# A change to a kernel

A Trainium2 kernel in raw Bass. Each change is traced through the code before it is run; then its result is given, and at the end why.

## The inputs

From the reference program:

~~~python
D_MODEL = 1024
BATCH = 1
SEQ = 256
DEPTH = 2
GRID_W = 64
CTX_LEN = 256
EPS = 1e-6
GLA_HEADS = 4
GLA_DV = D_MODEL // 2 // GLA_HEADS
GLA_DK = GLA_DV // 2
GLA_RANK = 16
GLA_NORMALIZER = 16.0
GLA_CHUNK = 64
CONV_CH = D_MODEL // 2
CONV_WIDTH = 31
ATT_HEAD_DIM = 128
ATT_HEADS = D_MODEL // ATT_HEAD_DIM
ATT_KV_HEADS = max(1, ATT_HEADS // 4)
ATT_BLOCK = 128
ROPE_THETA = 10000.0
MOE_GROUPS = 4
MOE_EXPERTS_PER_GROUP = 4
MOE_EXPERTS = MOE_GROUPS * MOE_EXPERTS_PER_GROUP
MOE_TOP_K = 2
MOE_HIDDEN = D_MODEL // 2
N_EVEN = (DEPTH + 1) // 2
N_ODD = DEPTH // 2
EVEN_SPLITS = [GLA_HEADS * GLA_DK, GLA_HEADS * GLA_DK, GLA_HEADS * GLA_DV, GLA_HEADS * GLA_DV,
               GLA_RANK, GLA_RANK, CONV_CH, CONV_CH]
EVEN_IN = int(sum(EVEN_SPLITS))
EVEN_MIX = GLA_HEADS * GLA_DV + CONV_CH
ODD_IN = (ATT_HEADS + 2 * ATT_KV_HEADS) * ATT_HEAD_DIM
ODD_MIX = ATT_HEADS * ATT_HEAD_DIM
kernel_name = "hybrid_gla_conv_gqa_hmoe_dit"
~~~

The reference program's inputs, by name, type and shape:

~~~text
x: float32 [1, 256, 1024]
c: float32 [1, 1024]
ctx: float32 [1, 256, 1024]
c_ctx: float32 [1024]
ada_w: float32 [2, 1024, 6144]
ada_b: float32 [2, 6144]
even_w_in: float32 [1, 1024, 2592]
even_dec_w_f: float32 [1, 16, 256]
even_dec_b_f: float32 [1, 256]
even_dec_w_b: float32 [1, 16, 256]
even_dec_b_b: float32 [1, 256]
even_gla_norm_g: float32 [1, 128]
even_conv_w: float32 [1, 31, 1, 512]
even_conv_b: float32 [1, 512]
even_conv_norm_g: float32 [1, 512]
even_conv_norm_b: float32 [1, 512]
even_w_out: float32 [1, 1024, 1024]
odd_w_in: float32 [1, 1024, 1536]
odd_q_norm_g: float32 [1, 128]
odd_k_norm_g: float32 [1, 128]
odd_w_out: float32 [1, 1024, 1024]
moe_w_group: float32 [2, 1024, 4]
moe_b_group: float32 [2, 4]
moe_w_router: float32 [2, 1024, 4, 4]
moe_b_router: float32 [2, 4, 4]
moe_w_gate: float32 [2, 16, 1024, 512]
moe_w_up: float32 [2, 16, 1024, 512]
moe_w_down: float32 [2, 16, 512, 1024]
final_norm_g: float32 [1024]
~~~

## The kernel

This version passes the check below. Parts that the changes do not touch are left out, as marked.

~~~python
from contextlib import ExitStack
import numpy as np
import concourse.bass as bass
from concourse import mybir
ALU = mybir.AluOpType
ACT = mybir.ActivationFunctionType
F32 = mybir.dt.float32
I32 = mybir.dt.int32
U32 = mybir.dt.uint32
AX_X = mybir.AxisListType.X
P = 128
D = 1024
KC = D // P
NT = 4
NLAT = 2
# ... lines 16 to 23 left out
HEADS, KV, HD = 8, 2, 128
NEXP, EPG = 16, 4
# ... lines 26 to 33 stand in the diff
NO_TOKEN = 2 * NT * P
SLOTS = 6
# ... lines 36 to 42 stand in the diff
C_END = C_SUM + NEXP + EPG
A_Q, A_K, A_V, A_R, A_U, A_MIX = 0, 1024, 2048, 4096, 6144, 6144 + NPT * 2 * SEG
A_END = A_MIX + 4096
M_H2, M_XG, M_XT, M_HID, M_HT, M_Y, M_SM = 0, 2048, 4096, 6144, 7168, 8192, 10240
O_Q, O_KV, O_QT, O_KT, O_P, O_PT, O_O = 0, 2048, 4096, 6144, 7168, 8192, 10240
ADA_GROUPS = ((0, 0, 2, (1,)), (0, 2, 4, (4,)), (1, 0, 6, (1, 4)))
def constant_table():
    t = np.zeros((P, C_END), np.float32)
    r = np.arange(P)
    same = (r[:, None] // CHUNK) == (r[None, :] // CHUNK)
# ... lines 53 to 69 left out
    for j in range(NLAT):
        t[:, C_COS + 64 * j:C_COS + 64 * j + 64] = np.cos(ang[j * P:(j + 1) * P])
        t[:, C_SIN + 64 * j:C_SIN + 64 * j + 64] = np.sin(ang[j * P:(j + 1) * P])
# ... lines 73 to 82 stand in the diff
    out = [("g", l, 0), ("u", l, 0)]
    for e in range(1, NE[l]):
# ... lines 85 to 101 left out
    at = {b: k for k, b in enumerate(freed)}
# ... lines 103 to 115 left out
    after = range(len(freed), len(freed) + 3)
    order = sorted(at, key=at.get)
    return [slot[b] for b in order] + [k % SLOTS for k in after], [nth[b] for b in order], [need[b] for b in order]
def hybrid_dit(nc, A, out):
    stream, loads, front = weight_stream()
    SLOT, NTH, NEED = ring_places(stream, loads, front)
    at = {b: i for i, b in enumerate(stream)}
    ctx = ExitStack()
    with ctx:
        def sb(name, shape, dt=F32):
            return ctx.enter_context(nc.sbuf_tensor(name, shape, dt))
        sems = {}
        def sem(name):
            if name not in sems:
                sems[name] = ctx.enter_context(nc.semaphore(name))
            return sems[name]
# ... lines 132 to 135 left out
        cst = sb("cst", [P, C_END])
        modT = sb("modT", [P, KC * 24])
        cpar = sb("cpar", [P, NPT, 35])
# ... lines 139 to 145 stand in the diff
        x = xh[:, 0:4 * D].rearrange("p (j n) -> p j n", j=NT)
        hT = xh[:, 4 * D:8 * D].rearrange("p (c n) -> p c n", c=KC)
# ... lines 148 to 151 left out
        ident = cst[:, C_ID:C_ID + P]
        ones = cst[:, C_ONE:C_ONE + P]
        eps = cst[:, C_EPS:C_EPS + 1]
        modrow = mla[:, :].rearrange("r (b n) -> r b n", b=2)
        def view(o, *dims):
            n = int(np.prod(dims))
            v = ar[:, o:o + n]
            if len(dims) == 2:
                v = v.rearrange("p (a b) -> p a b", a=dims[0])
            if len(dims) == 3:
                v = v.rearrange("p (a b c) -> p a b c", a=dims[0], b=dims[1])
            return v
# ... lines 164 to 183 left out
        att_sum = k_t
        res = view(A_U, 2, 512)
# ... lines 186 to 192 stand in the diff
        ohT = view(O_O, HEADS, 256)
        rt = view(O_PT, 4, 512)
        moff = [M_SM]
        def small(n):
            o = moff[0]
            moff[0] += n
            assert moff[0] <= A_END
            return ar[:, o:o + n]
        w_rt, r_bias = ar[:, M_XG:M_XG + KC * 32], ar[:, M_XG + KC * 32:M_XG + KC * 32 + 20]
        lg = small(NT * 20)
# ... lines 203 to 214 stand in the diff
        key_rows, key_diag = view(M_H2, 8, P), view(M_H2 + 8 * P, 8, P)
        half = 2 * NLAT * NTL
        assert half + NTL + 9 <= 2 * NT * NTL
# ... lines 218 to 222 left out
        first_hot = view(M_HID, 2, NT * CAP[0])
        key_hit = yb[:, :, 512:1024]
        posy, posy_early = sm[:, 16:24].bitcast(I32), sm[:, 8:16].bitcast(I32)
# ... lines 226 to 234 stand in the diff
        def arrived(eng, i):
            eng.wait_ge(arrival(i), 16 * NTH[i])
        def flat(i):
            return ring[:, SLOT[i], :] if SLOT[i] < SLOTS else beside[SLOT[i] - SLOTS]
        def blk(i):
            return flat(i).rearrange("p (c n) -> p c n", c=KC)
# ... lines 241 to 246 left out
        LAST = NEXP
        ATT_BANK, KET_BANK, O_BANK = ((0, 1, 2, 3), (4, 5, 6, 7)), ((4, 5), (1, 3)), ((0, 2), (4, 6))
        KV_BANK = (((4, 5), (1, 3)), ((1, 3), (5, 7)))
# ... lines 250 to 257 left out
        def wait_proj(eng, u):
# ... lines 259 to 261 left out
            elif n == 3:
                eng.wait_ge(sem("block_used"), at["ein", 0, kind] + 1)
# ... lines 264 to 267 left out
        def wait_oproj(eng, u):
            if oproj_last(u):
                eng.wait_ge(sem("block_used"), at["oin", 0, {"kv": 2, "q0": 0, "q1": 1}[OUNITS[u][0]]] + 1)
            else:
                eng.wait_ge(sem("oproj"), sum(1 for v in range(u + 1) if not oproj_last(v)))
        def wait_res(eng, l, u):
            n = NT if l == 0 else NLAT
            h, j = u // n, u % n
            if j == n - 1:
                eng.wait_ge(sem("block_used"), at["eout" if l == 0 else "oout", 0, h] + 1)
            else:
                eng.wait_ge(sem("res_ps"), (0 if l == 0 else 2 * (NT - 1)) + (n - 1) * h + j + 1)
        def wait_expert(eng, kind, l, e):
            if isinstance(e, int):
# ... lines 282 to 285 left out
                eng.wait_ge(sem("block_used"), at[kind, l, e] + 1)
            else:
                eng.wait_ge(sem("block_used"), 3 * e + (at[kind, l, 2] - 5))
# ... lines 289 to 291 left out
        def xgt_copy(l, p, k):
# ... lines 293 to 295 left out
            return (xgT[:, p, 4 * k:4 * k + 4, 0:n],
                    ps[:, 3 + k, 0:4 * n].rearrange("p (c n) -> p c n", c=4))
        Y_BANK = 3
# ... lines 299 to 304 stand in the diff
            n = (512, 256)[k]
            return yb[:, p, 512 * k:512 * k + n], ps[:, 5 + k, 0:n]
        def store_y(tile, p, done):
            to = y_rows.rearrange("(t s) n -> t s n", s=CAP[0])[tile, :, :]
            nc.scalar.dma_start(to[:, 0:768], yb[0:CAP[0], p, 0:768]).then_inc(done, 16)
            nc.scalar.dma_start(to[:, 768:D].rearrange("(g q) n -> q g n", g=3),
                                yb[CAP[0]:P, p, 0:768].rearrange("q (g n) -> q g n", g=3)).then_inc(done, 16)
# ... lines 312 to 314 left out
        GATE_BANK = {(0, 2): (0, 2), (0, 5): (5, 7), (1, 2): (5, 6), (1, 5): (7, 1)}
# ... lines 316 to 345 left out
        def _(sp):
            def src(b):
# ... lines 348 to 364 left out
            def load(i, s, wide=None):
                if NEED[i]:
                    sp.wait_ge(sem("block_used"), NEED[i])
                sp.dma_start(blk(i) if wide is None else wide, s).then_inc(arrival(i), 16)
            sp.dma_start(c_cols[:, 0, :], A["c"].rearrange("a (p c) -> p (a c)", c=KC)).then_inc(sem("c_in"), 16)
            sp.dma_start(c_cols[:, 1, :], A["c_ctx"].rearrange("(p c) -> p c", c=KC)).then_inc(sem("c_in"), 16)
            sp.dma_start(cst[:, :], A["consts"]).then_inc(sem("consts_in"), 16)
            def moe_stream(l):
                def expert_load(kind, e, to=None):
                    to = e if to is None else to
# ... lines 375 to 377 left out
                if l == 1:
                    sp.wait_ge(sem("block_used"), at["oin", 0, 1] + 1)
# ... lines 380 to 392 left out
                with sp.Fori(0, NEXP // 2 - 3) as t:
                    for kind, e in turn if l == 0 else turn[1:] + [("d", 5)]:
                        i = at[kind, l, e]
                        sp.wait_ge(sem("block_used"), NEED[i] + SLOTS * t)
# ... lines 397 to 410 left out
            def overflow_stream(l):
# ... lines 412 to 415 left out
                with sp.If(n > first):
                    with sp.Fori(first, n) as t:
                        e = sp.value_load(ov_e[:, bass.ds(t, 1)], min_val=0, max_val=NEXP - 1)
                        for k, kind in enumerate("gud"):
                            sp.wait_ge(sem("block_used"), i0 + k - SLOTS + 1)
                            sp.dma_start(flat(i0 + k), expert_src(kind, l, e))\
                              .then_inc(sem(f"ov_weights{l}"), 16)
                        sp.wait_ge(sem(f"ov_step{l}"), OV_STEPS[l] * (t - first) + OV_D)
                        sp.sem_inc(sem("waits_passed"), 1)
            for b in loads[:front]:
                load(at[b], src(b))
            for b in stream[front:at[("g", 0, 0)]]:
# ... lines 428 to 434 stand in the diff
                    sp.wait_ge(sem(f"yg_in{NT - 1}"), 32)
                load(at[b], src(b))
            moe_stream(1)
            overflow_stream(1)
            sp.wait_ge(sem("out_stored"), 16 * NLAT)
        @block.tensor
        def _(pe):
            def mm(o, l, r, start=True, stop=True):
                return nc.tensor.matmul(o, l, r, start=start, stop=stop)
            def ada_block(g, n):
# ... lines 445 to 456 left out
                m.then_inc(sem("block_used"), 1)
# ... lines 458 to 579 left out
                m.then_inc(sem("block_used" if n == 3 else "proj"), 1)
# ... lines 581 to 709 left out
                        m.then_inc(sem("block_used" if j == n_tiles - 1 else "res_ps"), 1)
                        if h == 1:
                            beside_out(l, j)
            def even_out():
# ... lines 714 to 717 left out
                for c in (4, 5, 6, 7, 0, 1, 2, 3):
# ... lines 719 to 722 left out
                    for j in range(NT):
                        m = nc.tensor.matmul(ps[:, j, :], mix[:, c, j * P:(j + 1) * P], blk(i)[:, c, :], start=(c == 4),
                                             stop=(c == 3), skip_group_check=True)
                        if c == 3:
                            m.then_inc(sem("block_used" if j == NT - 1 else "res_ps"), 1)
# ... lines 728 to 731 left out
                for j in range(NT):
# ... lines 733 to 735 left out
                    m.then_inc(sem("block_used" if j == NT - 1 else "res_ps"), 1)
                    beside_out(0, j)
            def rows_and_router(l):
# ... lines 739 to 758 left out
                if l == 1:
                    pe.wait_ge(sem("x_added"), 2 * NT + 2 * NLAT)
# ... lines 761 to 784 left out
                if l == 1:
                    pe.wait_ge(sem("h2_act"), NT + NLAT)
# ... lines 787 to 804 left out
            def do_product(l, p, up, w):
                bank = 1 if up else 0
                for c in range(KC):
                    if l == 0:
                        for g in range(3):
                            m = mm(ps[32 * g:32 * g + 32, bank, 0:3 * P], xgT[:, p, c, 32 * g:32 * g + 32],
                                   w[:, c, 0:3 * P], c == 0, c == KC - 1)
                        for g in range(3):
                            m = nc.tensor.matmul(ps[96:128, bank, g * P:(g + 1) * P], xgT[:, p, c, 32 * g:32 * g + 32],
                                                 w[:, c, 3 * P:HID], start=c == 0 and g == 0,
                                                 stop=c == KC - 1 and g == 2, skip_group_check=True)
                        continue
                    wv = w[:, c, :].rearrange("p (i k) -> p i k", k=4)
                    for g in range(2):
# ... lines 819 to 824 stand in the diff
                        return hidT[:, p, c, 32 * g:32 * g + 32]
                    for c in range(HC):
                        for g in range(3):
                            mm(ps[32 * g:32 * g + 32, 5, :], tokens(g, c), w[:, c, 0:512], c == 0, c == HC - 1)
                        for g in range(2):
                            nc.tensor.matmul(ps[96:128, 5, 256 * g:256 * g + 256], tokens(g, c), w[:, c, 768:D],
                                             start=c == 0 and g == 0, stop=c == HC - 1 and g == 1,
                                             skip_group_check=True)
                    for c in range(HC):
                        for g in range(3):
                            mm(ps[32 * g:32 * g + 32, 6, 0:256], tokens(g, c), w[:, c, 512:768], c == 0, c == HC - 1)
                        m = mm(ps[96:128, 6, 0:256], tokens(2, c), w[:, c, 768:D], c == 0, c == HC - 1)
                    return m
                for c in range(HC):
                    for h in range(2):
                        m = mm(ps[64 * h:64 * h + 64, Y_BANK, :], hidT[:, p, c % 2, 64 * (c // 2):64 * (c // 2) + 64],
                               w[:, c, h * 512:(h + 1) * 512], c == 0, c == HC - 1)
                return m
# ... lines 843 to 855 left out
            def gate_up(l, e, p, i, t, up):
                pe.wait_ge(arrival(i), 16 * NTH[i] + 16 * t)
                if not up:
                    if isinstance(e, int) and e == 0:
                        pe.wait_ge(sem("xgT_act"), l + 1)
                    if l == 0 or not (isinstance(e, int) and e == 0):
# ... lines 862 to 868 stand in the diff
                if not (isinstance(e, int) and e == 0):
                    if l == 0:
# ... lines 871 to 877 stand in the diff
                        m = nc.tensor.matmul(acc(j, h), mixw[64 * h:64 * h + 64, p, j * P:(j + 1) * P],
                                             yb[64 * h:64 * h + 64, p, 0:512], start=False, stop=True, skip_group_check=True)
                return m
            def mix_in(e, p):
                pe.wait_ge(sem("y_dve"), EB[1] + e + 1)
                do_mix(p).then_inc(sem("mixed"), 1)
            def key_spread():
                pe.wait_ge(sem("mix_src"), 2)
                pe.wait_ge(sem("hid_ready"), EB[1] + 1)
                mm(ps[:, 1, :], ones, key_diag[:, 0:4, :].rearrange("p a b -> p (a b)"))
                mm(ps[:, 3, :], ones, key_diag[:, 4:8, :].rearrange("p a b -> p (a b)")).then_inc(sem("mix_src_ps"), 1)
# ... lines 889 to 909 stand in the diff
                if l == 0:
                    first_xt()
# ... lines 912 to 919 left out
                    key_spread()
# ... lines 921 to 927 stand in the diff
                    down(l, e - 1, 1 - p, i + 2, t)
# ... lines 929 to 949 left out
            def overflow(l, n):
                i0, b = OV_PLACE[l], 1 - l
                first = 1 - l
                if l == 1:
                    pe.wait_ge(sem("mixed"), NT + NEXP)
                with pe.If(n > first):
                    if l == 0:
                        pe.wait_ge(sem("hid_ready"), NE[0])
                        pe.wait_ge(sem("y_act"), NEXP)
                        pe.wait_ge(sem("y_dve"), NEXP)
                    with pe.Fori(first, n) as k:
                        t = k - first
                        pe.wait_ge(sem(f"ov_step{l}"), OV_STEPS[l] * t + OV_XGT)
                        pe.wait_ge(sem(f"ov_weights{l}"), 48 * t + 48)
                        do_product(l, b, False, blk(i0))
                        do_product(l, b, True, blk(i0 + 1)).then_inc(sem(f"ov_step{l}"), 1)
                        pe.wait_ge(sem(f"ov_step{l}"), OV_STEPS[l] * t + OV_HIDT)
                        wd = flat(i0 + 2).rearrange("p (c n) -> p c n", c=HC)
                        do_down(l, b, wd).then_inc(sem(f"ov_step{l}"), 1)
# ... lines 969 to 982 left out
            def odd_mixer():
# ... lines 984 to 986 left out
                for u, (kind, j) in enumerate(OUNITS):
# ... lines 988 to 997 left out
                    m.then_inc(sem("block_used" if oproj_last(u) else "oproj"), 1)
# ... lines 999 to 1013 left out
                pe.wait_ge(sem("qkT_taken"), KV + NLAT)
                pe.wait_ge(sem("oproj_taken"), len(OUNITS))
                def score(u):
# ... lines 1017 to 1019 left out
                    mm(ps[:, u % 3, :], qhT[:, h, j * P:(j + 1) * P], khT[:, h // 4, :]).then_inc(sem("score_ps"), 1)
# ... lines 1021 to 1073 left out
        def _(act):
            chain = [0]
            def link(ins):
                chain[0] += 1
                ins.then_inc(sem("act_chain"), 1)
                act.wait_ge(sem("act_chain"), chain[0])
            A_ = nc.scalar.activation
            def gates(l, sections=(2, 5)):
                for s in sections:
                    for r in ((0, 1) if l == 0 else (0,)):
                        for h in range(2):
                            act.wait_ge(sem("gate_rows"), gate_unit(l, s, r, h) + 1)
                            to, bank = gb[:, gate_slot(l, s, r), h * 512:(h + 1) * 512], GATE_BANK[l, s][h]
# ... lines 1087 to 1089 left out
                            else:
                                A_(to, ps[:, bank, :], ACT.Copy).then_inc(sem("gate_taken"), 1)
            def mod_taken(g, bank):
                act.wait_ge(sem("mod_cols"), g + 1)
                o, w = MOD_AT[ADA_GROUPS[g][0], (0, 1, 0)[g]][:2]
                A_(modT[:, o:o + KC * w], ps[:, bank, 0:KC * w], ACT.Copy).then_inc(sem("mod_taken"), 1)
# ... lines 1096 to 1099 left out
            def first_norm():
# ... lines 1101 to 1107 left out
                A_(rstd[:, 0:NT], ss[:, 8:8 + NT], ACT.Sqrt).then_inc(sem("root_done"), 1)
# ... lines 1109 to 1124 left out
            def row_root(k, j):
# ... lines 1126 to 1130 left out
                A_(rstd[:, j:j + 1], ss[:, 8 + j:9 + j], ACT.Sqrt).then_inc(sem("root_done"), 1)
# ... lines 1132 to 1157 left out
            def first_xgt(l):
                act.wait_ge(sem("xgT_ps"), l + 1)
                wait_expert(act, "u", l, -2)
                A_(*xgt_copy(l, 0, 0), ACT.Copy).then_inc(sem("xgT_act"), 1)
            def silu(l, e, p):
# ... lines 1163 to 1175 stand in the diff
            def last_taken():
# ... lines 1177 to 1185 stand in the diff
                if l == 0:
                    last_taken()
# ... lines 1188 to 1196 left out
                n = act.value_load(ov_n, min_val=0, max_val=MAXOV)
                step(NEXP - 1, 1)
# ... lines 1199 to 1209 stand in the diff
                    with act.Fori(first, n) as k:
                        t = k - first
                        act.wait_ge(sem(f"ov_step{l}"), OV_STEPS[l] * t + OV_GU)
                        A_(hid[:, b, 0:hid_width(l)], ps[:, 0, 0:hid_width(l)], ACT.Silu).then_inc(sem(f"ov_step{l}"), 1)
# ... lines 1214 to 1249 left out
            def decays(pt):
                for d in range(2):
# ... lines 1252 to 1254 left out
                    A_(lastS[:, 2 * pt + d, :], end, ACT.Copy).then_inc(sem("last_ready"), 1)
# ... lines 1256 to 1269 left out
            def outputs_taken(pt):
                for hh in range(2):
                    h = 2 * pt + hh
                    act.wait_ge(sem("o_sum"), h + 1)
                    A_(mix[:, h, :], ps[:, O_BANK[pt][hh], :], ACT.Copy).then_inc(sem("o_copied"), 1)
# ... lines 1275 to 1328 left out
            def odd_mixer():
# ... lines 1330 to 1338 left out
                for u, (kind, j) in enumerate(OUNITS):
# ... lines 1340 to 1357 left out
                    elif kind != "kv" and j == NLAT - 1:
                        half = int(kind[1])
# ... lines 1360 to 1386 left out
            def query_columns(h4, j):
                act.wait_ge(sem("qkT_ps"), KV + 2 * h4 + j + 1)
                A_(qhT[:, 4 * h4:4 * h4 + 4, j * P:(j + 1) * P],
                   ps[:, 7 if h4 else 6 + j, :].rearrange("p (a b) -> p a b", a=4), ACT.Copy).then_inc(sem("qkT_taken"), 1)
# ... lines 1391 to 1397 left out
            def head_out(h):
                act.wait_ge(sem("oh_ps"), h + 1)
                A_(ohT[:, h, :], ps[:, 5 + h % 2, 0:256], ACT.Copy).then_inc(sem("oh_taken"), 1)
            for j in range(NT):
                src = A["x"] if j < NLAT else A["ctx"]
                act.dma_start(x[:, j, :], src[0, (j % 2) * P:(j % 2 + 1) * P, :]).then_inc(sem(f"x_in{j}"), 16)
            act.wait_ge(sem("c_in"), 32)
            act.wait_ge(sem("silu_zero"), 1)
            A_(silu_c[:, :, 10:12], c_cols[:, :, :].rearrange("p r c -> p c r"), ACT.Silu).then_inc(sem("silu_ready"), 1)
# ... lines 1407 to 1417 left out
            for j in range(NLAT):
                act.wait_ge(sem("sq_done"), SQBASE[3] + NLAT + j)
# ... lines 1420 to 1422 left out
                A_(rstd[:, j:j + 1], ss[:, 8 + j:9 + j], ACT.Sqrt).then_inc(sem("root_done"), 1)
# ... lines 1424 to 1427 left out
        def _(dve):
            chain = [0]
            def link(ins):
                chain[0] += 1
                ins.then_inc(sem("dve_chain"), 1)
                dve.wait_ge(sem("dve_chain"), chain[0])
            V = nc.vector
            def ada_added(g):
# ... lines 1436 to 1438 left out
                for h in range(2):
                    dve.wait_ge(sem("block_used"), ada_last(g, h) + 1)
# ... lines 1441 to 1448 left out
            def first_norm():
                dve.wait_ge(sem("sq_done"), NT)
                mean_square(NT, D, MS[0])
                for j in range(NT):
                    V.tensor_scalar(xn0[:, j, :], x[:, j, :], rstd[:, j:j + 1], None, ALU.mult).then_inc(sem("xn0_ready"), 1)
# ... lines 1454 to 1472 left out
            def combined_norm():
                def weighted(j):
                    dve.wait_ge(sem("y_scaled"), j + 1)
                    link(V.scalar_tensor_tensor(yg[j][:, 0, :], yg[j][:, 1, :], w2[:, j:j + 1], yg[j][:, 0, :],
                                                ALU.mult, ALU.add))
                def last_added(j):
                    dve.wait_ge(sem("mixed"), j + 1)
                    b = 4 + 2 * (j % 2)
                    V.tensor_tensor(yg[j][:, 0, :], yg[j][:, 0, :], ps[:, b:b + 2, :].rearrange("p a b -> p (a b)"), ALU.add)\
                        .then_inc(sem("mix_taken"), 1)
                    dve.wait_ge(sem("mix_taken"), j + 1)
                def gated(j):
                    slot = 2 + (0 if j < NLAT else 1)
# ... lines 1486 to 1516 left out
            def router(l):
# ... lines 1518 to 1561 left out
                def r12(name):
                    return R[name][:, 0:2 * n].rearrange("p (k j) -> p k j", k=2)
# ... lines 1564 to 1574 left out
                link(V.tensor_reduce(r12("ek"), r32("t12"), AX_X, ALU.add))
                V.tensor_scalar(r12("ne"), r12("ek"), -1.0, float(NEXP - 1), ALU.mult, ALU.add)
                link(V.tensor_tensor(r32("lower"), experts_row, r12("ek").unsqueeze(3).to_broadcast([P, 2, n, 16]), ALU.is_lt))
                dve.wait_ge(sem("ranks"), l + 1)
                cap = CAP[l]
# ... lines 1580 to 1586 left out
                for e in range(2 - l):
                    hot = pick if l == 1 else first_hot[:, e, :].rearrange("p (j n) -> p j n", j=NT)
# ... lines 1589 to 1595 left out
                V.tensor_reduce(r12("r12"), r32("t12"), AX_X, ALU.add)
# ... lines 1597 to 1603 left out
                link(V.tensor_tensor(ct, R["r12"][:, 0:2 * n].unsqueeze(2).to_broadcast([P, 2 * n, MAXOV]),
                                     thr.to_broadcast([P, 2 * n, MAXOV]), ALU.is_ge))
# ... lines 1606 to 1614 stand in the diff
                V.tensor_tensor(slot_hot[:, 0:2 * n, :], ps[:, 1, 384:512].unsqueeze(1).to_broadcast([P, 2 * n, P]),
                                R["sl"][:, 0:2 * n].unsqueeze(2).to_broadcast([P, 2 * n, P]), ALU.is_equal)
# ... lines 1617 to 1622 left out
                py = r12("py") if l == 0 else key_cols[:, 0:4].rearrange("p (k j) -> p k j", k=2)
# ... lines 1624 to 1632 left out
            def weights_and_overflow(l):
# ... lines 1634 to 1644 left out
                if l == 0:
                    py = R["py"].rearrange("p (k j) -> p k j", k=2)
# ... lines 1647 to 1650 left out
                    link(V.scalar_tensor_tensor(posy_early, not_now, 4096.0, R["py"], ALU.mult, ALU.add))
                    link(V.scalar_tensor_tensor(not_now, R["tile"], float(EARLY), last_w, ALU.is_lt, ALU.add))
                    V.scalar_tensor_tensor(now3[:, :, 0:2], not3[:, :, 0:2], 4096.0, py[:, :, 0:2], ALU.mult, ALU.add)
                    V.scalar_tensor_tensor(now3[:, :, 2:4], last3[:, :, 2:4], 4096.0, py[:, :, 2:4], ALU.mult, ALU.add)\
# ... lines 1655 to 1663 stand in the diff
                for d in (1, 2, 4, 8):
                    link(V.tensor_copy(b[:, 0:d], a[:, 0:d]))
                    link(V.tensor_tensor(b[:, d:16], a[:, d:16], a[:, 0:16 - d], ALU.add))
                    a, b = b, a
                link(V.tensor_copy(ov_n, a[0:1, 15:16]))
# ... lines 1669 to 1675 stand in the diff
                if l == 1:
                    link(V.tensor_copy(key_cols[:, 4:8].rearrange("p (k j) -> p k j", k=2),
                                       sm[:, 0:8].rearrange("p (k j) -> p k j", k=2)[:, :, 0:n]))
                    for b in range(2):
                        dve.wait_ge(sem(f"h2_stored{b}"), 8 * (NT + NLAT))
                    V.tensor_tensor(key_diag, ident.unsqueeze(1).to_broadcast([P, 8, P]),
                                    key_cols.unsqueeze(2).to_broadcast([P, 8, P]), ALU.mult).then_inc(sem("mix_src"), 1)
            def mix_weights(e, p):
                first = isinstance(e, int) and e < 2
                if not first:
                    dve.wait_ge(sem("mixed"), NT + e - 1)
                do_mix_weights(e, p)
            def do_mix_weights(e, p):
                col = slot_col[:, e:e + 1] if isinstance(e, int) else slot_col[:, bass.ds(e, 1)]
                V.scalar_tensor_tensor(key_hit[:, p, :], key_rows[:, 0:4, :].rearrange("p a b -> p (a b)"), col,
# ... lines 1691 to 1694 left out
            def gated_y(p):
                return V.tensor_tensor(yb[:, p, 0:512], ps[:, Y_BANK, :], gb[:, 1, 0:512], ALU.mult)
# ... lines 1697 to 1708 stand in the diff
                    for r in range(3):
                        cols = hid[32 * r:32 * r + 32, p, 0:3 * P].rearrange("s (q i c) -> s q c i", q=3, c=HC)
                        for q in range(3):
                            V.transpose(hidT[32 * q:32 * q + 32, p, :, 32 * r:32 * r + 32], cols[:, q, :, :])
                    for g in range(3):
                        m = V.transpose(hidT[96:P, p, :, 32 * g:32 * g + 32],
                                        hid[96:P, p, g * P:(g + 1) * P].rearrange("s (i c) -> s c i", c=HC))
                    return m
                for r in range(4):
                    cols = hid[32 * r:32 * r + 32, p, 0:256].rearrange("s (q i c) -> s q c i", q=4, c=2)
                    for q in range(4):
                        m = V.transpose(hidT[32 * q:32 * q + 32, p, 0:2, 32 * r:32 * r + 32], cols[:, q, :, :])
                return m
# ... lines 1722 to 1742 stand in the diff
                    gated_y(p).then_inc(sem("y_dve"), 1)
            def experts(l):
                if l == 0:
                    first_xgt()
# ... lines 1747 to 1750 left out
                if l == 1:
                    dve.wait_ge(sem("mix_src_ps"), 2)
# ... lines 1753 to 1759 stand in the diff
                    if not last:
                        rows_turned(l, e + 1, 1 - p)
# ... lines 1762 to 1782 left out
            def overflow(l, n):
                first, b = 1 - l, 1 - l
                with dve.If(n > first):
# ... lines 1786 to 1792 stand in the diff
                        dve.wait_ge(sem(f"ov_step{l}"), OV_STEPS[l] * t + OV_HID)
                        do_hidden_t(l, b).then_inc(sem(f"ov_step{l}"), 1)
                        dve.wait_ge(sem(f"ov_step{l}"), OV_STEPS[l] * t + OV_D)
                        if l == 0:
                            dve.wait_ge(sem("y_stored1"), 256)
                            V.tensor_copy(*y_copy(1, 0))
                            V.tensor_copy(*y_copy(1, 1)).then_inc(sem("ov_step0"), 1)
                        else:
                            dve.wait_ge(sem("mixed"), NT + NEXP)
                            do_mix_weights(k + NEXP, 0)
                            gated_y(0).then_inc(sem("ov_step1"), 1)
                            dve.wait_ge(sem("ov_step1"), OV_MIX * t + OV_MIX)
            def residual(l, n_tiles, base):
                for h in range(2):
# ... lines 1807 to 1872 left out
            def decayed(pt):
                for d in range(2):
                    for k, (dst, src) in enumerate(((q_t[pt], qT), (k_t[pt], kT))):
                        dve.wait_ge(sem("qk_exp"), 4 * pt + 2 * d + k + 1)
                        V.tensor_tensor(dst[:, d, :], dst[:, d, :], src[:, pt, :], ALU.mult).then_inc(sem("qk_ready"), 1)
# ... lines 1878 to 1900 left out
            def recurrence(pt):
                dve.wait_ge(sem("dec_ready"), 2 * pt + 2)
                for k in range(7):
                    for d in range(2):
# ... lines 1905 to 1907 left out
                        src = ps[:, KV_BANK[pt][d][n % 2], (n // 2) * P:(n // 2 + 1) * P]
# ... lines 1909 to 2043 left out
        def _(pool):
            chain = [0]
            def link(ins):
                chain[0] += 1
                ins.then_inc(sem("pool_chain"), 1)
                pool.wait_ge(sem("pool_chain"), chain[0])
# ... lines 2050 to 2083 left out
                    pool.wait_ge(sem("xgT_dve"), EB[l] + e - 1 - l)
# ... lines 2085 to 2102 left out
                    pool.wait_ge(sem("xgT_dve"), EB[l] + NEXP - l)
# ... lines 2104 to 2136 left out
                        pool.wait_ge(sem("block_used"), at["u" if j == 2 else "d", 0, LAST] + 1)
# ... lines 2138 to 2146 left out
            small = [(par_rows[0:31, :], A["even_conv_w"].rearrange("a w b n -> (a w b) n")),
# ... lines 2148 to 2169 left out
                    pool.wait_ge(sem("block_used"), at["u", 0, 2] + 1)
# ... lines 2171 to 2206 left out
~~~

## The check

Each version is built for the chip and then run in the instruction-level simulator with its race detector on. The run must end, and the outputs must be finite and agree with the reference within bounds. A version can fail by a data race, a semaphore race, a deadlock, NaN or inf, wrong values, a read of memory that it has not written, or a refusal by the build. The simulator fills memory that was never written with NaN and refuses most reads of bytes that still belong to an earlier tile. The race detector takes semaphore waits and drains, with what follows from them, as order. Queue order serves between TensorE's matmuls and transposes, except in the row-tile case below; on another engine it does not order a compute instruction's write after an earlier compute instruction's read, whatever the distance. It also counts as data races, when nothing orders them, two engines on one PSUM bank and 32-partition quadrant, reads included; two matmuls from different row tiles of one tiling mode into one bank and quadrant; and two Pool instructions in which different Q7 cores both read or both write the same 16 partitions, the cores being counted from each operand's start partition. A wait on an engine's compute instruction covers its earlier compute instructions. Most reads of SBUF or PSUM bytes last written under another tensor's name are refused, padding included.

## Change 1, to the kernel above

~~~diff
--- before.py
+++ after.py
@@ -26,8 +26,10 @@
 HID = 512
 HC = HID // P
 CAP = (96, 64)
-MAXOV = 10
-assert max((2 * n * P - 2) // cap for n, cap in zip((NT, NLAT), CAP)) == MAXOV
+NARROW = 32
+FULL = 2 * NT * P // (CAP[0] + NARROW + 1)
+MAXOV = 2 * FULL + (2 * NT * P - FULL * (CAP[0] + NARROW + 1) > CAP[0])
+assert MAXOV >= (2 * NLAT * P - 2) // CAP[1]
 NTL = NEXP + MAXOV + 1
 NE = (NEXP + 1, NEXP)
 EPS = 1e-6
@@ -36,7 +38,7 @@
 BW = KC * 512
 GRID_W = 64
 C_ID, C_LO, C_UP, C_ONE, C_TRI, C_COS, C_SIN = 0, 128, 256, 384, 512, 640, 768
-C_EPS, C_W4, C_E, C_OVI, C_TOK, C_SEL = 896, 897, 901, 917, 933, 937
+C_EPS, C_W4, C_E, C_TOK, C_SEL = 896, 897, 901, 917, 921
 C_ADD = C_SEL + 12
 C_THR = C_ADD + 3
 C_SUM = C_THR + 2 * MAXOV
@@ -73,10 +75,11 @@
     t[:, C_EPS] = EPS
     t[:, C_W4:C_W4 + 4] = [4, 3, 2, 1]
     t[:, C_E:C_E + NEXP] = np.arange(NEXP)
-    t[:, C_OVI:C_OVI + 16] = np.arange(16)
     t[:, C_TOK:C_TOK + NT] = r[:, None] + P * np.arange(NT)[None, :] - NO_TOKEN
     for l in range(2):
         t[:, C_THR + MAXOV * l:C_THR + MAXOV * (l + 1)] = CAP[l] * np.arange(1, MAXOV + 1)
+        if l == 0:
+            t[:, C_THR + 1:C_THR + MAXOV] -= CAP[0] - NARROW
     return t
 BESIDE = (("u", 0, 2), ("g", 1, 2), ("u", 1, 2))
 def moe_blocks(l):
@@ -139,7 +142,7 @@
         silu_c = sb("silu_c", [P, KC, 42])
         ss = sb("ss", [P, 16])
         rstd = sb("rstd", [P, 16])
-        sm = sb("sm", [P, 64])
+        sm = sb("sm", [P, 60])
         ps = ctx.enter_context(nc.psum_tensor("ps", [P, 8, 512], F32))
         h2_rows = nc.dram_tensor("h2_rows", (NT * P, D), F32, kind="Internal").ap()
         y_rows = nc.dram_tensor("y_rows", ((NEXP + MAXOV) * CAP[0], D), F32, kind="Internal").ap()
@@ -186,7 +189,7 @@
         h2s, xg, xgT = view(M_H2, 2, D), view(M_XG, 2, D), view(M_XT, 2, KC, P)
         hid, hidT, yb = view(M_HID, 2, HID), view(M_HT, 2, HC, P), view(M_Y, 2, D)
         yg = [hflat[:, 0:2048].rearrange("p (k n) -> p k n", k=2), modrow, view(M_XT, 2, D), view(M_HID, 2, D)]
-        last_mix = view(M_H2, 3, 512)
+        last_mix = view(M_H2, 512)
         q_tok, kv_tok = view(O_Q, 2, D), view(O_KV, NT, 512)
         qhT, khT = view(O_QT, HEADS, 256), view(O_KT, KV, 512)
         prob, probT = view(O_P, 2, 512), view(O_PT, 2, NT, 256)
@@ -203,12 +206,12 @@
         R = {k: small(NT * n) for k, n in dict(
             gm=1, ge=4, gx=4, gs=1, pg=1, eq=4, sc=4, mx=1, ohg=4, el=4, m1=1, oh1=4, e2=4, m2=1,
             oh2=4, dd=1, ex=1, dn=1, rd=1, M12=32, MM=20, t12=32, lower=32,
-            ek=2, r12=2, kk=2, ke=2, sl=2, ne=2, xk=2, tile=2, py=2, tmp=16).items()}
+            ek=2, r12=2, kk=2, ke=2, sl=2, ne=2, xk=2, tile=2, py=2, pb=2, tmp=16).items()}
         nov, inc, inc2 = (small(NEXP) for _ in range(3))
         cmp_c, cmp_t, ov_t = small(NEXP * MAXOV), small(2 * NT * MAXOV), small(17 * MAXOV)
         tile_hot = small(2 * NT * NTL)
         slot_hot = view(M_Y, 2 * NT, P)
-        last_hot = small(NT * CAP[0]).rearrange("p (j n) -> p j n", j=NT)
+        last_hot = small(NT * NARROW).rearrange("p (j n) -> p j n", j=NT)
         last_w, not_now = small(2 * NT), small(2 * NT)
         logitsT = view(M_Y + 2 * NT * P, 512)
         w1, w2 = sm[:, 0:4], sm[:, 4:8]
@@ -226,9 +229,9 @@
         EARLY = NEXP - 2
         idx = sm[:, 24:24 + NTL].bitcast(I32)
         idxc = sm[:, 24 + NTL:26 + NTL].bitcast(I32)
-        ov_n = sm[0:1, 53:54].bitcast(I32)
-        ov_e = sm[0:1, 54:54 + MAXOV].bitcast(I32)
-        assert 26 + NTL <= 53 and 54 + MAXOV <= 64
+        ov_n = sm[0:1, 26 + NTL:27 + NTL].bitcast(I32)
+        ov_e = small(MAXOV)[0:1, :].bitcast(I32)
+        assert 27 + NTL <= 60 and MAXOV <= NEXP
         block = ctx.enter_context(nc.Block())
         def arrival(i):
             return sem(f"block_in{min(SLOT[i], SLOTS)}")
@@ -299,6 +302,8 @@
         IDX_BANK = (0, 3)
         def acc(j, h):
             return ps[:, 4 + 2 * j + h, :]
+        def narrow(l, e):
+            return l == 0 and isinstance(e, int) and e == LAST
         def hid_width(l):
             return 3 * P if l == 0 else HID // 2
         def y_copy(p, k):
@@ -428,7 +433,7 @@
                 load(at[b], src(b))
             moe_stream(0)
             for b in stream[at[("d", 0, LAST)] + 1:at[("g", 1, 0)]]:
-                if b == ("oin", 0, 0):
+                if b == ("oin", 0, 2):
                     for p in range(2):
                         sp.wait_ge(sem(f"y_stored{p}"), 256)
                 if b == ("oout", 0, 0):
@@ -819,6 +824,18 @@
                         m = mm(ps[64 * g:64 * g + 64, bank, 0:256], xgT[:, p, c, 0:64],
                                wv[:, :, 2 * g:2 * g + 2], c == 0, c == KC - 1)
                 return m
+            def narrow_product(p, up, w):
+                for c in range(KC):
+                    for q in range(4):
+                        m = mm(ps[32 * q:32 * q + 32, int(up), 0:P], xgT[:, p, c, 0:NARROW],
+                               w[:, c, q * P:(q + 1) * P], c == 0, c == KC - 1)
+                return m
+            def narrow_down(p, w):
+                for c in range(HC):
+                    for q in range(4):
+                        m = mm(ps[32 * q:32 * q + 32, 5, 0:256], hidT[:, p, c, 0:NARROW],
+                               w[:, c, 256 * q:256 * q + 256], c == 0, c == HC - 1)
+                return m
             def do_down(l, p, w):
                 if l == 0:
                     def tokens(g, c):
@@ -862,7 +879,10 @@
                         pe.wait_ge(sem("xgT_dve"), EB[l] + e + 1 - l)
                 if not (isinstance(e, int) and e == 0 and l == 0):
                     pe.wait_ge(sem("hid_ready" if up else "silu_done"), EB[l] + e)
-                do_product(l, p, up, blk(i)).then_inc(sem("block_used"), 1)
+                if narrow(l, e):
+                    narrow_product(p, up, blk(i)).then_inc(sem("block_used"), 1)
+                else:
+                    do_product(l, p, up, blk(i)).then_inc(sem("block_used"), 1)
             def down(l, e, p, i, t):
                 pe.wait_ge(arrival(i), 16 * NTH[i] + 16 * t)
                 pe.wait_ge(sem("hidT_ready"), EB[l] + e + 1)
@@ -871,7 +891,10 @@
                         pe.wait_ge(sem("y_act"), e)
                     pe.wait_ge(sem("y_dve"), EB[l] + e)
                 wd = flat(i).rearrange("p (c n) -> p c n", c=HC)
-                do_down(l, p, wd).then_inc(sem("block_used"), 1)
+                if narrow(l, e):
+                    narrow_down(p, wd).then_inc(sem("block_used"), 1)
+                else:
+                    do_down(l, p, wd).then_inc(sem("block_used"), 1)
             def do_mix(p):
                 for j in range(NLAT):
                     for h in range(2):
@@ -889,21 +912,18 @@
             def last_turned():
                 pe.wait_ge(sem("mix_src"), 1)
                 for j in range(NT):
-                    nc.tensor.transpose(ps[0:96, 7, j * P:(j + 1) * P], last_hot[:, j, 0:96], ident)
-                    for g, b in enumerate((7, 5, 6)):
-                        m = mm(ps[96:P, b, j * P:(j + 1) * P], last_hot[:, j, 32 * g:32 * g + 32], ident)
+                    for q in range(4):
+                        m = mm(ps[32 * q:32 * q + 32, 7, j * P:(j + 1) * P], last_hot[:, j, :], ident)
                 m.then_inc(sem("mix_src_ps"), 1)
             def mix_rows(j):
                 if j == 0:
-                    pe.wait_ge(sem("y_act"), NE[0])
                     pe.wait_ge(sem("y_dve"), NE[0])
                 if j >= 2:
                     pe.wait_ge(sem("mix_taken"), j - 1)
                 b, cols = 4 + 2 * (j % 2), slice(j * P, (j + 1) * P)
-                mm(ps[:, b, :], last_mix[0:96, 0, cols], yb[0:96, 0, 0:512])
-                mm(ps[:, b + 1, 0:256], last_mix[0:96, 0, cols], yb[0:96, 0, 512:768])
-                for g in range(3):
-                    m = mm(ps[:, b + 1, 256:512], last_mix[96:P, g, cols], yb[96:P, 0, 256 * g:256 * g + 256], g == 0, g == 2)
+                for q in range(4):
+                    part = slice(32 * q, 32 * q + 32)
+                    m = mm(ps[:, b + q // 2, 256 * (q % 2):256 * (q % 2) + 256], last_mix[part, cols], yb[part, 0, 0:256])
                 m.then_inc(sem("mixed"), 1)
             def experts(l):
                 pe.wait_ge(sem("h2_act"), NT + NLAT if l else NT)
@@ -921,7 +941,7 @@
                 def step(e, p, i, t):
                     gate_up(l, e, p, i, t, False)
                     if isinstance(e, int) and e == 1:
-                        pe.wait_ge(sem("mix_src_taken"), 4 + 2 * l)
+                        pe.wait_ge(sem("mix_src_taken"), 1 + 2 * l)
                     elif l == 1:
                         mix_in(e - 2, p)
                     gate_up(l, e, p, i + 1, t, True)
@@ -1163,13 +1183,12 @@
                 wait_expert(act, "g", l, e)
                 if not (isinstance(e, int) and e < 2 and l == 0):
                     act.wait_ge(sem("hidT_ready"), EB[l] + e - 1)
-                A_(hid[:, p, 0:hid_width(l)], ps[:, 0, 0:hid_width(l)], ACT.Silu).then_inc(sem("silu_done"), 1)
+                hw = P if narrow(l, e) else hid_width(l)
+                A_(hid[:, p, 0:hw], ps[:, 0, 0:hw], ACT.Silu).then_inc(sem("silu_done"), 1)
             def y_half(e, p):
                 wait_expert(act, "d", 0, e)
                 y_free(act, e, p)
                 A_(*y_copy(p, 0), ACT.Copy).then_inc(sem("y_act"), 1)
-                if isinstance(e, int) and e == LAST:
-                    return
                 act.wait_ge(sem("y_act"), e + 1)
                 act.wait_ge(sem("y_dve"), e + 1)
                 store_y(e, p, sem(f"y_stored{p}"))
@@ -1177,9 +1196,7 @@
                 act.wait_ge(sem("mix_src_ps"), 1)
                 for b in range(2):
                     act.wait_ge(sem(f"h2_stored{b}"), 8 * NT)
-                A_(last_mix[0:96, 0, :], ps[0:96, 7, :], ACT.Copy).then_inc(sem("mix_src_taken"), 1)
-                for g, b in enumerate((7, 5, 6)):
-                    A_(last_mix[96:P, g, :], ps[96:P, b, :], ACT.Copy).then_inc(sem("mix_src_taken"), 1)
+                A_(last_mix, ps[:, 7, :], ACT.Copy).then_inc(sem("mix_src_taken"), 1)
             def experts(l):
                 first_xgt(l)
                 silu(l, 0, 0)
@@ -1199,11 +1216,7 @@
                 if l == 0:
                     step(LAST, 0)
                 overflow(l, n)
-                if l == 0:
-                    A_(rstd[:, 15:16], eps, ACT.Sqrt)
-                    y_half(LAST, 0)
-                else:
-                    A_(rstd[:, 15:16], eps, ACT.Sqrt)
+                A_(rstd[:, 15:16], eps, ACT.Sqrt)
             def overflow(l, n):
                 first, b = 1 - l, 1 - l
                 with act.If(n > first):
@@ -1606,9 +1619,13 @@
                 V.tensor_reduce(r12("xk"), r32("t12"), AX_X, ALU.add)
                 link(V.tensor_reduce(R["kk"][:, 0:2 * n], ct, AX_X, ALU.add))
                 V.scalar_tensor_tensor(r12("sl"), r12("kk"), -float(cap), r12("r12"), ALU.mult, ALU.add)
+                if l == 0:
+                    V.tensor_scalar(r12("pb"), r12("kk"), 2.0, float(CAP[0] - NARROW), ALU.is_ge, ALU.mult)
                 V.tensor_tensor(r12("ke"), r12("kk"), r12("ek"), ALU.add)
                 link(V.tensor_tensor(r12("xk"), r12("xk"), r12("ne"), ALU.add))
                 link(V.scalar_tensor_tensor(r12("xk"), r12("kk"), 0.0, r12("xk"), ALU.is_gt, ALU.mult))
+                if l == 0:
+                    V.tensor_tensor(r12("sl"), r12("sl"), r12("pb"), ALU.add)
                 link(V.tensor_tensor(r12("tile"), r12("xk"), r12("ke"), ALU.add))
                 th = tile_hot[:, 0:2 * n * NTL].rearrange("p (t k) -> p t k", t=2 * n)
                 th4 = tile_hot[:, 0:2 * n * NTL].rearrange("p (k j t) -> p k j t", k=2, t=NTL)
@@ -1655,9 +1672,9 @@
                         .then_inc(sem("positions"), 1)
                     dve.wait_ge(sem("positions"), 1)
                     link(V.tensor_tensor(last_w, last_w, sm[:, 0:2 * NT], ALU.mult))
-                    hot = slot_hot[:, :, 0:CAP[0]]
-                    link(V.tensor_tensor(hot, hot, last_w.unsqueeze(2).to_broadcast([P, 2 * NT, CAP[0]]), ALU.mult))
-                    V.tensor_tensor(last_hot, slot_hot[:, 0:NT, 0:CAP[0]], slot_hot[:, NT:2 * NT, 0:CAP[0]], ALU.add)\
+                    hot = slot_hot[:, :, 0:NARROW]
+                    link(V.tensor_tensor(hot, hot, last_w.unsqueeze(2).to_broadcast([P, 2 * NT, NARROW]), ALU.mult))
+                    V.tensor_tensor(last_hot, slot_hot[:, 0:NT, 0:NARROW], slot_hot[:, NT:2 * NT, 0:NARROW], ALU.add)\
                         .then_inc(sem("mix_src"), 1)
                 a, b = inc, inc2
                 link(V.tensor_copy(a, nov))
@@ -1669,7 +1686,7 @@
                 tv = ov_t[0:1, 0:16 * MAXOV].rearrange("p (i k) -> p i k", k=16)
                 te = ov_t[0:1, 16 * MAXOV:17 * MAXOV]
                 link(V.tensor_tensor(tv, a[0:1, :].unsqueeze(1).to_broadcast([1, MAXOV, 16]),
-                                     cst[0:1, C_OVI:C_OVI + MAXOV].unsqueeze(2).to_broadcast([1, MAXOV, 16]), ALU.is_le))
+                                     cst[0:1, C_E:C_E + MAXOV].unsqueeze(2).to_broadcast([1, MAXOV, 16]), ALU.is_le))
                 link(V.tensor_reduce(te, tv, AX_X, ALU.add))
                 link(V.tensor_scalar(te, te, float(NEXP - 1), None, ALU.min))
                 V.tensor_copy(ov_e, te).then_inc(sem("routed"), 1)
@@ -1697,12 +1714,17 @@
             def first_xgt():
                 dve.wait_ge(sem("xgT_ps"), 1)
                 V.tensor_copy(*xgt_copy(0, 0, 1)).then_inc(sem("xgT_dve"), 1)
-            def do_rows_turned(l, p):
-                for g in range(CAP[l] // 32):
+            def do_rows_turned(l, p, n):
+                for g in range(n // 32):
                     slots = slice(32 * g, 32 * g + 32)
                     for q in range(4):
                         m = V.transpose(xgT[32 * q:32 * q + 32, p, :, slots],
                                         xg[slots, p, :].rearrange("s (c q i) -> s q c i", c=KC, q=4)[:, q, :, :])
+                return m
+            def narrow_hidden_t(p):
+                for q in range(4):
+                    part = slice(32 * q, 32 * q + 32)
+                    m = V.transpose(hidT[part, p, :, 0:NARROW], hid[part, p, 0:P].rearrange("s (i c) -> s c i", c=HC))
                 return m
             def do_hidden_t(l, p):
                 if l == 0:
@@ -1722,21 +1744,25 @@
             def rows_turned(l, e, p):
                 dve.wait_ge(sem(f"xg_in{p}"), 16 * (XGB[l][p] + 1 - l * (1 - p)) + 8 * (e - p))
                 wait_expert(dve, "u", l, e - 2)
-                do_rows_turned(l, p).then_inc(sem("xgT_dve"), 1)
+                do_rows_turned(l, p, NARROW if narrow(l, e) else CAP[l]).then_inc(sem("xgT_dve"), 1)
             def hidden(l, e, p):
                 dve.wait_ge(sem("silu_done"), EB[l] + e + 1)
                 wait_expert(dve, "u", l, e)
-                hw = hid_width(l)
+                hw = P if narrow(l, e) else hid_width(l)
                 V.tensor_tensor(hid[:, p, 0:hw], hid[:, p, 0:hw], ps[:, 1, 0:hw], ALU.mult).then_inc(sem("hid_ready"), 1)
             def hidden_t(l, e, p):
                 dve.wait_ge(sem("hid_ready"), EB[l] + e + 1)
                 wait_expert(dve, "d", l, e - 2)
-                do_hidden_t(l, p).then_inc(sem("hidT_ready"), 1)
+                if narrow(l, e):
+                    narrow_hidden_t(p).then_inc(sem("hidT_ready"), 1)
+                else:
+                    do_hidden_t(l, p).then_inc(sem("hidT_ready"), 1)
             def y_half(l, e, p):
                 wait_expert(dve, "d", l, e)
                 if l == 0:
                     y_free(dve, e, p)
-                    V.tensor_copy(*y_copy(p, 1)).then_inc(sem("y_dve"), 1)
+                    to, src = (yb[:, p, 0:256], ps[:, 5, 0:256]) if narrow(l, e) else y_copy(p, 1)
+                    V.tensor_copy(to, src).then_inc(sem("y_dve"), 1)
                 else:
                     if not (isinstance(e, int) and e < 2):
                         dve.wait_ge(sem("mixed"), NT + e - 1)
@@ -1753,7 +1779,7 @@
                     for k, b in enumerate((1, 3)):
                         V.tensor_copy(key_rows[:, 4 * k:4 * k + 4, :].rearrange("p a n -> p (a n)"), ps[:, b, :])\
                             .then_inc(sem("mix_src_taken"), 1)
-                    dve.wait_ge(sem("mix_src_taken"), 6)
+                    dve.wait_ge(sem("mix_src_taken"), 3)
                 def step(e, p, last=False):
                     if l == 1:
                         mix_weights(e - 1, 1 - p)
@@ -1786,7 +1812,7 @@
                     with dve.Fori(first, n) as k:
                         t = k - first
                         dve.wait_ge(sem(f"ov_xg{l}"), 16 * t + 16)
-                        do_rows_turned(l, b).then_inc(sem(f"ov_step{l}"), 1)
+                        do_rows_turned(l, b, CAP[l]).then_inc(sem(f"ov_step{l}"), 1)
                         dve.wait_ge(sem(f"ov_step{l}"), OV_STEPS[l] * t + OV_SILU)
                         hw = hid_width(l)
                         V.tensor_tensor(hid[:, b, 0:hw], hid[:, b, 0:hw], ps[:, 1, 0:hw], ALU.mult).then_inc(sem(f"ov_step{l}"), 1)
~~~

### Trace

1. The hunks in order:
- Constants: CAP[0] stays 96; NARROW=32, FULL and MAXOV are computed, C_OVI is dropped, and layer-0 thresholds from the second on drop by 64.
- `sm` goes from 64 to 60 columns. `last_mix` is 512 wide, `pb` is added, `last_hot` is NT*32, and `ov_n`/`ov_e` move.
- `narrow(l, e)` is added. The y_stored wait in the SP stream moves from ("oin",0,0) to ("oin",0,2).
- PE: `narrow_product` (banks 0/1), `narrow_down` (bank 5), `last_turned` (bank 7 only), `mix_rows` (banks 4..7, no y_act wait), and mix_src_taken 4+2l becomes 1+2l.
- ACT: silu width P, no y_half for LAST, one `last_mix` copy.
- DVE: `pb` slot shift, narrow transposes, bank 5 copied to `yb[:, 0, 0:256]`, and a wait of 3 on mix_src_taken.

2. Sizes. FULL = 1024//129 = 7 and MAXOV = 14 + (1024-903=121 > 96) = 15. The cheapest two extra tiles cost 129 tokens and one costs 97, so 15 is the true worst case. Layer 1 needs 510//64 = 7. NTL = 16+15+1 = 32, so `idx` is sm 24..55, `idxc` is 56..57 and `ov_n` is 58; the assert sees 59 <= 60. The `half` assert sees 128+32+9 = 169 <= 256. `C_E` holds 0..15 and 15 of these are read.

3. Does the arena overflow? Changes: pb +8, cmp_c +80, cmp_t +40, ov_t +85, tile_hot +40, ov_e +15, last_hot -256. Net +12 floats. A_END depends on SEG in a left-out line, so the total cannot be formed; growth is tiny.

4. Slots. Rank 96 gives kk=1 and sl=0; rank 127 gives sl=31. Rank 128 gives kk=2 and sl = 128-192+64 = 0. Rank 224 gives kk=3 and sl = 224-288+64 = 0. `pb` is written after the link on kk and added to `sl` after two links. Tile 16 is the first overflow tile of the first overflowing expert, hence kk=1 with at most 32 rows. The highest y row is 31*96 = 2976, below the 4096 offset. Values agree.

5. Is the narrow hidden layout consistent? Quadrant q of bank 0/1 holds hidden units 128q..128q+127 for 32 tokens. `rearrange("s (i c) -> s c i", c=HC)` sends unit 128q+4i+c to partition 32q+i, chunk c. The full form sends the same unit to the same place, so `w[:, c, ...]` in the down product matches. Only `xgT[..., 0:NARROW]` is read, and `rows_turned` writes those columns with n=32.

6. Do interleaved groups in `narrow_down` clear each other? For c=0 the four q calls start in quadrants 0..3 of bank 5. The Trainium skill's PSUM page makes a zero region one bank by the quadrants written, so each q group is separate. These are also column tiles with K=128, one row tile, on disjoint partitions. Clean. `narrow_product` has the same shape in banks 0 and 1.

7. `last_turned`: four matmuls per j, lhsT `last_hot[:, j, :]` of 128x32, to bank 7 quadrants 0..3. All have K=128, and each weight row is repeated in all quadrants. ACT copies bank 7 once, so mix_src_taken reaches 1. PE waits for 1 at layer 0; DVE adds two in layer 1, giving 3, which both PE (1+2) and DVE (3) await. Counts balance.

8. The removed y_act wait in `mix_rows`. ACT no longer reads bank 5 for LAST, and y_act stops at 16. Printed `overflow` asks NEXP = 16; `down` for LAST asks e = 16. `y_dve` >= 17 covers DVE's copy of bank 5 and the write of `yb[:, 0, 0:256]`. The ACT store of the earlier tile in `yb` p=0 is covered by `y_free(dve, e, p)`, whose body is left out. No count fails here.

9. Now the new matmuls in `mix_rows`: `m = mm(ps[:, b + q // 2, 256 * (q % 2):...], last_mix[part, cols], yb[part, 0, 0:256])` with part = 32q..32q+31. For j=0, b=4:
- q=0: K partitions 0..31, row tile 0, output bank 4 columns 0..255, all 128 partitions.
- q=1: K partitions 32..63, row tile 32, output bank 4 columns 256..511, all 128 partitions.
- q=2: row tile 64, bank 5 columns 0..255.
- q=3: row tile 96, bank 5 columns 256..511.

Do disjoint columns or the queue save q=0 and q=1? The PSUM page says two TensorE writes from different row tiles of one tiling mode into one bank and quadrant collide, and that software must order them. The check likewise excludes queue order across row tiles, and it goes by bank and quadrant, not bytes. Both calls use a 32-row by 128-column tile, so the mode is the same. Nothing stands between them: only `m.then_inc(sem("mixed"), 1)` follows after q=3, and the waits at the top precede q=0.

10. How did the old lines differ? They used K=96 (rows 0..95) and then K=32 at row 96. The 96-row operand takes the full-height mode, and the three 32-row matmuls into bank b+1 all sit on row tile 96. No two different row tiles of one mode shared a bank. `do_mix` also gives its two 64-row tiles separate banks through `acc(j, h)`. The new pairs (0,1) and (2,3) break that separation for every j.

11. Is the path always taken? The `def mix_rows` caller is in left-out lines, but `last_added(j)` waits on "mixed" j+1 for each j, and layer-1 thresholds such as NT+e-1 count these four increments. They run regardless of overflow count. The moved y_stored wait in SP still precedes the oin loads that remain; the position of ("oin",0,2) is in the unseen stream, and it touches no count.

12. Weighing. Arithmetic, layout and semaphore totals close. The overlap in `mix_rows` at j=0, q=0 against q=1 in bank 4, across all quadrants, is unconditional and unordered. The values would come out right in a serial simulation, so the race detector should report first. The forecast is a data race in PSUM.

Verdict before the run: it fails with a data race (chance of passing: 5 in 100).

### Result

The version failed with a data race.

~~~text
PsumBankConflict: PSUM bank conflict (core 0): PE WRITE(ps) and the earlier PE WRITE(ps) both use PSUM bank 4, partitions 0-31, and nothing orders them: the earlier instruction is PE instruction #3051 and engine PE is only synchronized with PE instructions through #3050. PSUM collision: two Tensor Engine matmuls from different row tiles (stationary operands at SBUF partitions 0 and 32, tiling mode 32x128) write the same PSUM bank quadrant (partitions 0-127 and 0-127) without ordering. The PE array runs different row tiles of one tiling mode concurrently; on trn2 this is NRT error 1004 (PSUM_COLLISION) at 4 or more fp32 columns per matmul and silently wrong sums at 1-2 columns.
Prior Instruction I-2884 :  PE Matmult wait:S[y_dve]>=17 out=[dt.float32@ps_set+2048:[[4096, 128], [1, 256]]] in=[dt.float32@ar_set+8192:[[12528, 32], [1, 256]], dt.float32@ar_set:[[12528, 32], [1, 128]]] start_tensor_calc=True stop_tensor_calc=True tile_size=(32, 128) tile_position=(0, 0) 
Current Instruction I-2885 :  PE Matmult out=[dt.float32@ps_set+2304:[[4096, 128], [1, 256]]] in=[dt.float32@ar_set+409088:[[12528, 32], [1, 256]], dt.float32@ar_set+400896:[[12528, 32], [1, 128]]] start_tensor_calc=True stop_tensor_calc=True tile_size=(32, 128) tile_position=(32, 0) 
~~~

## Trying a fix

Steps 9, 10 and 12 found it: I-2884 and I-2885 are q=0 and q=1 of `mix_rows` at j=0, at `tile_position` (0, 0) and (32, 0), both in bank 4. Each bank needs a completed wait between its row tiles. The semaphore pool has no spare, so `mix_src_ps` serves.

~~~diff
--- before.py
+++ after.py
@@ -922,7 +922,10 @@
                     pe.wait_ge(sem("mix_taken"), j - 1)
                 b, cols = 4 + 2 * (j % 2), slice(j * P, (j + 1) * P)
-                for q in range(4):
+                for q in (0, 2, 1, 3):
                     part = slice(32 * q, 32 * q + 32)
                     m = mm(ps[:, b + q // 2, 256 * (q % 2):256 * (q % 2) + 256], last_mix[part, cols], yb[part, 0, 0:256])
+                    if q == 2:
+                        m.then_inc(sem("mix_src_ps"), 1)
+                        pe.wait_ge(sem("mix_src_ps"), j + 2)
                 m.then_inc(sem("mixed"), 1)
             def experts(l):
@@ -1776,5 +1779,5 @@
                 hidden_t(l, 0, 0)
                 if l == 1:
-                    dve.wait_ge(sem("mix_src_ps"), 2)
+                    dve.wait_ge(sem("mix_src_ps"), NT + 2)
                     for k, b in enumerate((1, 3)):
                         V.tensor_copy(key_rows[:, 4 * k:4 * k + 4, :].rearrange("p a n -> p (a n)"), ps[:, b, :])\
~~~

Order 0, 2, 1, 3 opens one row tile per bank, and the wait on q=2 also covers q=0. `mix_src_ps` counts 1 from `last_turned`, 2 to 5 from the four rows and 6 from `key_spread`, which DVE now awaits as NT + 2. ACT's wait for 1 precedes the extra increments through `mix_src_taken`. A wait on `mix_src_ps` in a left-out line, or a fault the first one hid, is the remaining risk; a pass is likelier. Chance of passing: 84 in 100.

The patched version passed the check.

The run confirms that the wait inside `mix_rows` cures the race and that six counts of `mix_src_ps` suffice for `NT + 2`, though not on a chip. The narrow tile stays. Given up is overlap: q=1 waits for q=2 as well, which is in another bank. "The semaphore pool has no spare" rests on no printed line or message. No other printed place needs mending.

## Why change 1 failed

Different row tiles of one tiling mode may not write one bank and quadrant unordered, by the check and the Trainium skill's PSUM page. Before the change, the only 32-row matmuls of `mix_rows`, three for each j, all started at row 96; a 96-row operand does not fit a 32-row tile, so the others were not in that mode. A chip is exposed too: the page measured error 1004 at four or more fp32 columns, and each matmul here writes 256.

The trace in hindsight. The forecast was right, and step 9 decided it. Recounted, 15 overflow tiles, the net of +12 floats and the four increments of `mixed` hold. Step 4 is false in "The highest y row is 31*96 = 2976": 31 tiles have 2976 rows, so the highest index is 2975, and the comparison with 4096 still holds. Steps 3, 8 and 11 rested partly on left-out lines (`SEG`, `y_free`, the caller). The message settles that `mix_rows` runs. The patched version leaves the narrow layout and the slot arithmetic as the change made them and passes, so those doubts close, but only under the simulator and for the inputs of the run.

To carry over. When a contraction is split into operands of 32 or 64 partitions, list row tile, output bank and quadrants of each matmul; two row tiles of one mode in one bank and quadrant need a semaphore wait or a drain between them, even on disjoint columns.
